# A change to a kernel

A Trainium2 kernel in raw Bass for eight cores. Each change is traced through the code before it is run; then its result is given, and at the end why.

## The reference

~~~python
import jax
import jax.numpy as jnp
from jax import lax
D_MODEL = 1024
BATCH = 8
SEQ = 4096
DEPTH = 1
EPS = 1e-6
N_MEM = 256
Q_BLOCK = 128
A_HEADS = 8
A_HEAD_DIM = 64
A_WIDTH = A_HEADS * A_HEAD_DIM
DILATED_BRANCHES = ((128, 1), (512, 4), (2048, 16))
B_HEADS = 4
B_NOPE = 128
B_ROPE = 64
B_V = 128
B_WIDTH = B_HEADS * B_V
Q_LORA = 384
KV_LORA = 256
ROPE_THETA = 10000.0
MIX_WIDTH = A_WIDTH + B_WIDTH
IN_SPLITS = (A_WIDTH, A_WIDTH, A_WIDTH, Q_LORA, KV_LORA, B_ROPE)
D_IN = sum(IN_SPLITS)
SPLIT_POINTS = tuple(sum(IN_SPLITS[:i + 1]) for i in range(len(IN_SPLITS) - 1))
M_HEADS = 4
M_HEAD_DIM = 128
M_WIDTH = M_HEADS * M_HEAD_DIM
D_FF = -(-8 * D_MODEL // (3 * 256)) * 256
def rms_norm(x, g):
    xf = x.astype(jnp.float32)
    y = xf * lax.rsqrt(jnp.mean(xf * xf, axis=-1, keepdims=True) + EPS)
    return (y * g.astype(jnp.float32)).astype(x.dtype)
def alibi_slopes(n):
    return 2.0 ** (-8.0 * jnp.arange(1, n + 1, dtype=jnp.float32) / n)
def apply_rope(t, cos, sin):
    tf = t.astype(jnp.float32)
    t1, t2 = jnp.split(tf, 2, axis=-1)
    return jnp.concatenate([t1 * cos - t2 * sin, t2 * cos + t1 * sin], axis=-1).astype(t.dtype)
def dilated_attention(q, k, v, positions):
    S = q.shape[1]
    scale = A_HEAD_DIM ** -0.5
    slopes = alibi_slopes(A_HEADS)
    def block(start):
        t = start + jnp.arange(Q_BLOCK)
        qb = lax.dynamic_slice_in_dim(q, start, Q_BLOCK, axis=1)
        pq = lax.dynamic_slice_in_dim(positions, start, Q_BLOCK, axis=1)
        outs, lses = [], []
        for window, dil in DILATED_BRANCHES:
            n = window // (2 * dil)
            offs = jnp.arange(-n, n + 1) * dil
            idx = t[:, None] + offs[None, :]
            valid = (idx >= 0) & (idx < S)
            idx = jnp.clip(idx, 0, S - 1)
            kg = k[:, idx]
            vg = v[:, idx]
            pk = positions[:, idx]
            dist = jnp.abs(pq[:, :, None] - pk).astype(jnp.float32)
            s = jnp.einsum('bqhd,bqkhd->bhqk', qb, kg).astype(jnp.float32) * scale
            s = s - slopes[None, :, None, None] * dist[:, None]
            s = jnp.where(valid[None, None], s, -jnp.inf)
            lse = jax.nn.logsumexp(s, axis=-1)
            p = jnp.exp(s - lse[..., None]).astype(v.dtype)
            outs.append(jnp.einsum('bhqk,bqkhd->bqhd', p, vg))
            lses.append(lse)
        alpha = jax.nn.softmax(jnp.stack(lses), axis=0)
        alpha = jnp.transpose(alpha, (0, 1, 3, 2))[..., None]
        o = jnp.sum(alpha * jnp.stack(outs).astype(jnp.float32), axis=0)
        return o.astype(q.dtype)
    starts = jnp.arange(S // Q_BLOCK) * Q_BLOCK
    o = lax.map(block, starts)
    return jnp.moveaxis(o, 0, 1).reshape(q.shape)
def dense_attention(q, k, v, scale):
    S = q.shape[1]
    def block(start):
        qb = lax.dynamic_slice_in_dim(q, start, Q_BLOCK, axis=1)
        s = jnp.einsum('bqhd,bkhd->bhqk', qb, k).astype(jnp.float32) * scale
        p = jax.nn.softmax(s, axis=-1).astype(v.dtype)
        return jnp.einsum('bhqk,bkhd->bqhd', p, v)
    starts = jnp.arange(S // Q_BLOCK) * Q_BLOCK
    o = lax.map(block, starts)
    return jnp.moveaxis(o, 0, 1).reshape(q.shape[:3] + (v.shape[-1],))
def setup_inputs(seed: int = 0) -> dict:
    key = jax.random.key(seed)
    ks = jax.random.split(key, 24)
    def dense(k, fan_in, fan_out):
        return jax.random.normal(k, (DEPTH, fan_in, fan_out), jnp.float32) * fan_in ** -0.5
    def gain(k, n):
        return 1.0 + 0.02 * jax.random.normal(k, (DEPTH, n), jnp.float32)
    x = jax.random.normal(ks[0], (BATCH, SEQ, D_MODEL), jnp.float32)
    mem = jax.random.normal(ks[1], (BATCH, N_MEM, D_MODEL), jnp.float32)
    offset = jax.random.randint(ks[2], (BATCH, 1), 0, 1024, dtype=jnp.int32)
    positions = jnp.arange(SEQ, dtype=jnp.int32)[None, :] + offset
    return {
        'x': x,
        'mem': mem,
        'positions': positions,
        'norm_mix': gain(ks[3], D_MODEL),
        'w_in': dense(ks[4], D_MODEL, D_IN),
        'q_norm': gain(ks[5], Q_LORA),
        'w_q_up': dense(ks[6], Q_LORA, B_HEADS * (B_NOPE + B_ROPE)),
        'kv_norm': gain(ks[7], KV_LORA),
        'w_kv_up': dense(ks[8], KV_LORA, B_HEADS * (B_NOPE + B_V)),
        'gout_a': gain(ks[9], A_WIDTH),
        'gout_b': gain(ks[10], B_WIDTH),
        'w_out': dense(ks[11], MIX_WIDTH, D_MODEL),
        'norm_mem_q': gain(ks[12], D_MODEL),
        'norm_mem_kv': gain(ks[13], D_MODEL),
        'w_mq': dense(ks[14], D_MODEL, M_WIDTH),
        'w_mkv': dense(ks[15], D_MODEL, 2 * M_WIDTH),
        'w_mo': dense(ks[16], M_WIDTH, D_MODEL),
        'norm_ffn': gain(ks[17], D_MODEL),
        'w_gate': dense(ks[18], D_MODEL, D_FF),
        'w_up': dense(ks[19], D_MODEL, D_FF),
        'w_down': dense(ks[20], D_FF, D_MODEL),
        'norm_final': 1.0 + 0.02 * jax.random.normal(ks[21], (D_MODEL,), jnp.float32),
    }
def reference(x, mem, positions, norm_mix, w_in, q_norm, w_q_up, kv_norm, w_kv_up,
              gout_a, gout_b, w_out, norm_mem_q, norm_mem_kv, w_mq, w_mkv, w_mo,
              norm_ffn, w_gate, w_up, w_down, norm_final):
    B, S = x.shape[0], x.shape[1]
    M = mem.shape[1]
    half = B_ROPE // 2
    inv_freq = ROPE_THETA ** (-jnp.arange(half, dtype=jnp.float32) / half)
    ang = positions.astype(jnp.float32)[..., None] * inv_freq
    cos, sin = jnp.cos(ang), jnp.sin(ang)
    for l in range(DEPTH):
        h = rms_norm(x, norm_mix[l])
        proj = h @ w_in[l]
        qa, ka, va, cq, ckv, kr = jnp.split(proj, SPLIT_POINTS, axis=-1)
        hs_a = (B, S, A_HEADS, A_HEAD_DIM)
        o_a = dilated_attention(qa.reshape(hs_a), ka.reshape(hs_a), va.reshape(hs_a), positions)
        o_a = o_a.reshape(B, S, A_WIDTH)
        qb = (rms_norm(cq, q_norm[l]) @ w_q_up[l]).reshape(B, S, B_HEADS, B_NOPE + B_ROPE)
        q_nope, q_pe = jnp.split(qb, [B_NOPE], axis=-1)
        q_pe = apply_rope(q_pe, cos[:, :, None, :], sin[:, :, None, :])
        kvb = (rms_norm(ckv, kv_norm[l]) @ w_kv_up[l]).reshape(B, S, B_HEADS, B_NOPE + B_V)
        k_nope, v_b = jnp.split(kvb, [B_NOPE], axis=-1)
        k_pe = apply_rope(kr, cos, sin)
        k_pe = jnp.broadcast_to(k_pe[:, :, None, :], (B, S, B_HEADS, B_ROPE))
        q_b = jnp.concatenate([q_nope, q_pe], axis=-1)
        k_b = jnp.concatenate([k_nope, k_pe], axis=-1)
        o_b = dense_attention(q_b, k_b, v_b, (B_NOPE + B_ROPE) ** -0.5).reshape(B, S, B_WIDTH)
        mixed = jnp.concatenate([rms_norm(o_a, gout_a[l]), rms_norm(o_b, gout_b[l])], axis=-1)
        x = x + mixed @ w_out[l]
        hq = rms_norm(x, norm_mem_q[l])
        mk = rms_norm(mem, norm_mem_kv[l])
        mq = (hq @ w_mq[l]).reshape(B, S, M_HEADS, M_HEAD_DIM)
        mkv = (mk @ w_mkv[l]).reshape(B, M, 2, M_HEADS, M_HEAD_DIM)
        mkk, mvv = mkv[:, :, 0], mkv[:, :, 1]
        s = jnp.einsum('bshd,bmhd->bhsm', mq, mkk).astype(jnp.float32) * M_HEAD_DIM ** -0.5
        p = jax.nn.softmax(s, axis=-1).astype(mvv.dtype)
        mo = jnp.einsum('bhsm,bmhd->bshd', p, mvv).reshape(B, S, M_WIDTH)
        x = x + mo @ w_mo[l]
        hf = rms_norm(x, norm_ffn[l])
        x = x + (jax.nn.silu(hf @ w_gate[l]) * (hf @ w_up[l])) @ w_down[l]
    return rms_norm(x, norm_final)
~~~

## The kernel

This version passes the check below. Parts that the changes do not touch are left out, as marked.

~~~python
import numpy as np
import concourse.bass as bass
import concourse.mybir as mybir
from concourse.bass_utils import run_bass_kernel_spmd
F32 = mybir.dt.float32
BF16 = mybir.dt.bfloat16
I32 = mybir.dt.int32
U8 = mybir.dt.uint8
ALU = mybir.AluOpType
AF = mybir.ActivationFunctionType
S = 4096
D = 1024
# ... lines 13 to 88 left out
def build():
# ... lines 90 to 94 left out
    pos = din("pos", [1, S], I32)
    posc = din("posc", [128, 1024], I32)
    posk_in = din("posk", [128, 96], I32)
# ... lines 98 to 130 left out
    def view(off, shape, dtype):
# ... lines 132 to 139 left out
        elif len(shape) == 4:
            ap = ap.rearrange("p (a b c) -> p a b c", a=shape[1], b=shape[2])
        return ap
    def bcast_row(t):
        return bass.AP(t.tensor, 0, [[0, 128], [1, t.shape[1]]])
# ... lines 145 to 153 left out
    ones32 = view(2880, [128, 128], F32)
    mkkT = view(3392, [128, 4, 256], BF16)
    mvv = view(5440, [128, 2, 4, 130], BF16)
    maskb = view(4160, [128, 3, 256], BF16)
    poski = view(5696, [128, 96], I32)
# ... lines 159 to 173 left out
    posi = view(8192 + 24576, [128, S], I32)
# ... lines 175 to 208 left out
    gkvb = view(92928, [128, D], F32)
# ... lines 210 to 214 left out
    gff = view(40960, [128, D], F32)
    gfi = view(45056, [128, D], F32)
    junk2 = view(49152, [128, D], BF16)
    wmq = view(51968, [128, 8, 512], BF16)
    wmo = view(60160, [128, 4, D], BF16)
    mix = view(68352, [128, 8, 512], BF16)
    hgF = view(76544, [128, 8, 512], BF16)
    gmq = view(84736, [128, D], F32)
    wof = view(88832, [128, D], F32)
    motok = view(88832, [128, 4, 512], BF16)
    xn2 = [view(o_, [128, D], BF16) for o_ in (92928, 94976, 88832, 90880)]
    sqm = [view(o_, [128, 512], BF16) for o_ in (97024, 114432)]
    X = [view(98048, [128, 4, D], F32), view(122624, [128, 4, D], F32)]
    th = [view(118528 + i * 2048, [128, 512], F32) for i in range(2)]
    wd = view(139008, [128, 22, D], BF16)
    hq = view(184064, [128, 8, 512], BF16)
    PT6 = view(184064, [128, 4, 1024], BF16)
    moT = view(184064, [128, 4, 512], BF16)
    actT = [view(o_ + i * 1024, [128, 512], BF16) for o_, n_ in ((192256, 12), (115456, 3), (204544, 7)) for i in range(n_)]
    TILES = ([("q", i) for i in range(4)] + [("k", i) for i in range(4)] + [("cq", i) for i in range(3)] + [("v", i) for i in range(4)]
             + [("ckv", i) for i in range(2)] + [("kr", i) for i in range(2)] + [("pe", i) for i in range(4)])
    COL0 = {"q": 0, "k": 512, "v": 1024, "cq": 1536, "ckv": 1920, "kr": 2176}
    def taken(R):
        b, (kind, i) = R // NTILE, TILES[R % NTILE]
        if kind in ("q", "k", "v"):
            return "tA" if i % 2 == 0 else "tD", 6 * b + {"q": 0, "k": 2, "v": 4}[kind] + i // 2 + 1
        if kind in ("cq", "ckv"):
            return "lsq", 5 * b + (i if kind == "cq" else 3 + i) + 1
        return "rpA" if i % 2 == 0 else "rpB", 3 * b + (0 if kind == "kr" else 1 + i // 2) + 1
    DISTS = [(L, g, blk, off) for L in range(3) for g in range(16) for blk, off in ((b_, GROUPS[L][g][2]) for b_ in GROUPS[L][g][0])]
    def dists_at(b, k):
        n = 14 if b >= 1 else 0
        return [(b - 1) * 14 + i for i in range(n) if i * NTILE // 14 == k and (b - 1) * 14 + i < len(DISTS)]
    SLOTS = []
    for q in range(16):
        for kt in range(32):
            if q % 8 > 0 and kt == 6:
                SLOTS.append((q - 1, None))
            SLOTS.append((q, kt))
        if q % 8 == 7:
            SLOTS.append((q, None))
    SLOT_OF = {key: i for i, key in enumerate(SLOTS)}
    sems = {}
    def sem(name):
        if name not in sems:
            sems[name] = nc.alloc_semaphore(name)
        return sems[name]
    def sync(e):
        for t in range(2):
            e.dma_start(out=xt[t], in_=tokens(x, t)).then_inc(sem("xt%d" % t), 16)
        e.dma_start(out=cst_s, in_=cst).then_inc(sem("cst"), 16)
        for t in range(2, 4):
            e.dma_start(out=xt[t], in_=tokens(x, t)).then_inc(sem("xt%d" % t), 16)
# ... lines 268 to 275 stand in the diff
                e.dma_start(out=xt[tt], in_=tokens(x, 4 * b + tt)).then_inc(sem("xt%d" % tt), 16)
        def load_cs(b):
            if b >= 1:
                e.wait_ge(sem("rope"), 3 * b)
            for h in range(2):
                e.dma_start(out=cs[h * 64:h * 64 + 64, :, :], in_=cs_d[:, :, blk512(b)].rearrange("t p n -> p t n")).then_inc(sem("cs%d" % h), 16)
        def load_qk(p):
            if p >= 2:
                e.wait_ge(sem("S"), 48 * (p - 1))
            e.dma_start(out=kT[p % 2], in_=k_d[:, p, :]).then_inc(sem("qkT%d" % (p % 2)), 16)
            e.dma_start(out=qT[p % 2], in_=q_d[:, p, :]).then_inc(sem("qkT%d" % (p % 2)), 16)
        def load_v(p, o):
            n, L = 3 * p + o, DORDER[o]
            if n >= 3:
                e.wait_ge(sem("bank"), 8 * (n - 2))
            A = (16, 4, 1)[L]
            src = v_d[:, p * 128:(p + 1) * 128].rearrange("(a j i) c -> a i j c", a=A, j=32)
            for a in range(A):
                w = 128 // A
                e.dma_start(out=Vt[L][a * w:(a + 1) * w, :, :], in_=src[a]).then_inc(sem("V%d" % L), 16)
        load_x(1)
        for n, src, kind, row in ((1, ang[3], 1, 0), (2, ang[2], 1, 32), (3, ang[4], 0, 0), (3, ang[4], 0, 32)):
            e.wait_ge(sem("trig"), n)
            for c in range(4):
# ... lines 300 to 305 stand in the diff
            e.wait_ge(sem("tD"), 6 * b + 2)
            e.dma_start(out=q_d[:, :, blk512(b)], in_=qst[i]).then_inc(sem("qst%d" % i), 16)
            e.wait_ge(sem("tA"), 6 * b + 4)
            e.wait_ge(sem("tD"), 6 * b + 4)
            e.dma_start(out=k_d[:, :, blk512(b)], in_=kst[i]).then_inc(sem("kst%d" % i), 16)
            if b == 7:
                for n in ("qst", "kst"):
                    for i_ in range(2):
                        e.wait_ge(sem("%s%d" % (n, i_)), 64)
                e.wait_ge(sem("xn"), 32)
                load_qk(0)
            if b + 2 < 8:
                load_x(b + 2)
            e.wait_ge(sem("tA"), 6 * b + 6)
            e.wait_ge(sem("tD"), 6 * b + 6)
            e.dma_start(out=v_d[b * 512:(b + 1) * 512, :].rearrange("(t p) c -> p t c", p=128), in_=vst[i]).then_inc(sem("vst%d" % i), 16)
            if b == 7:
                for i_ in range(2):
                    e.wait_ge(sem("vst%d" % i_), 64)
                e.wait_ge(sem("pj"), 7 * NTILE)
                load_v(0, 0)
            e.wait_ge(sem("lat"), 5 * b + 5)
            e.wait_ge(sem("rope"), 3 * b + 3)
            e.dma_start(out=lat_d[:, :, blk512(b)], in_=lst[i]).then_inc(sem("lst%d" % i), 16)
            if b + 1 < 8:
                load_cs(b + 1)
        for i in range(2):
            e.wait_ge(sem("lst%d" % i), 64)
        def store_oa(p, c):
            e.wait_ge(sem("on"), 4 * p + c + 1)
            cc = slice(c * 1024, (c + 1) * 1024)
            e.dma_start(out=oa_d[:, p, cc], in_=oast[c]).then_inc(sem("oas%d" % c), 16)
        e.wait_ge(sem("pj"), 8 * NTILE)
        load_v(0, 1)
        e.wait_ge(sem("dabs"), len(DISTS))
        load_v(0, 2)
        e.wait_ge(sem("rope"), 24)
        e.wait_ge(sem("lat"), 40)
        e.wait_ge(sem("lss"), 40)
        load_qk(1)
        for p in range(4):
            if p == 3:
                e.wait_ge(sem("S"), 144)
                for b in range(4):
                    bs = slice(b * 1024, (b + 1) * 1024)
                    e.dma_start(out=ckvnT[:, :, bs], in_=lat_d[:, 3:5, bs]).then_inc(sem("lat%d" % b), 16)
            if p >= 1:
                store_oa(p - 1, 0)
            if p < 3:
                load_v(p + 1, 0)
            if p >= 1:
                store_oa(p - 1, 1)
                store_oa(p - 1, 2)
# ... lines 359 to 379 left out
        e.dma_start(out=gkvb, in_=bcast_row(g_memkv)).then_inc(sem("gkvb"), 16)
# ... lines 381 to 394 left out
        for q in range(16):
            if q == 8:
                e.wait_ge(sem("mkv"), 6)
            if q == 10:
                e.wait_ge(sem("obs0"), 80)
                load_mix(0)
                load_x2(0)
                e.dma_start(out=gmq, in_=bcast_row(g_memq)).then_inc(sem("gmq"), 16)
            if q >= 8:
                if q > 8:
                    e.wait_ge(sem("wog"), q - 8)
                e.dma_start(out=wof, in_=w_out[:, q - 8, :]).then_inc(sem("wof"), 16)
            e.wait_ge(sem("ob"), q + 1)
            e.dma_start(out=ob_d[:, 2 * (q // 8):2 * (q // 8) + 2, blk512(q % 8)], in_=obst[q % 2]).then_inc(sem("obs%d" % (q % 2)), 16)
        e.wait_ge(sem("PV5"), 256)
        e.wait_ge(sem("wbf"), 48)
        load_x2(1)
        e.dma_start(out=wd, in_=wd_bf).then_inc(sem("wd"), 16)
        for gt, src in ((gff, g_ffn), (gfi, g_fin)):
            e.dma_start(out=gt, in_=bcast_row(src)).then_inc(sem("gains"), 16)
        for i in range(2):
            e.wait_ge(sem("obs%d" % i), 128)
        load_mix(1)
        for g in range(8):
            if g >= 1:
                store(g - 1)
                if g + 1 < 8:
                    load_x2(g + 1)
            if g + 2 < 8:
                load_mix(g + 2)
        store(7)
        for tt in range(4):
            e.wait_ge(sem("st%d" % tt), 16 * 8)
    def gpsimd(e):
        for i, (a, n) in enumerate(((0, 256), (256, 256), (512, 512), (1536, 640), (2176, 256), (1024, 512))):
            e.dma_start(out=wi[:, :, a:a + n], in_=w_in[:, :, a:a + n]).then_inc(sem("wi%d" % i), 16)
        for hp in range(2):
            e.dma_start(out=wpe[:, :, hp * 256:(hp + 1) * 256], in_=w_qup[:, :, hp * 512 + 256:hp * 512 + 512]).then_inc(sem("wpe"), 16)
        for p in range(4):
            e.wait_ge(sem("qkT%d" % (p % 2)), 32 * (p // 2 + 1))
            if p >= 1:
                e.wait_ge(sem("S"), 48 * (p - 1) + 32)
            else:
                e.wait_ge(sem("pj"), 8 * NTILE)
            e.tensor_copy(out=kL[1].rearrange("p (j s i) -> p j s i", s=4, i=32), in_=kT[p % 2].rearrange("p (s j i) -> p j s i", s=4, j=32)).then_inc(sem("kL1"), 1)
            if p >= 1:
                e.wait_ge(sem("S"), 48 * p)
            else:
                e.wait_ge(sem("dabs"), len(DISTS))
            e.tensor_copy(out=kL[0].rearrange("p (j r i) -> p j r i", r=16, i=8), in_=kT[p % 2].rearrange("p (r j i) -> p j r i", r=16, j=32)).then_inc(sem("kL0"), 1)
        e.wait_ge(sem("S"), 176)
        for hp in range(2):
            e.dma_start(out=wq[hp], in_=w_qup[:, :, hp * 512:hp * 512 + 256]).then_inc(sem("wup"), 16)
# ... lines 448 to 453 stand in the diff
        e.wait_ge(sem("mkv"), 6)
        e.dma_start(out=wmq, in_=w_mq).then_inc(sem("wm"), 16)
        e.dma_start(out=wmo, in_=w_mo).then_inc(sem("wm"), 16)
        for c in range(8):
            e.wait_ge(sem("wof"), 16 * (c + 1))
            e.tensor_scalar(out=wo[:, c, :], in0=wof, scalar1=gc[:, 5 + c:6 + c], scalar2=None, op0=ALU.mult).then_inc(sem("wog"), 1)
        e.wait_ge(sem("wbf"), 48)
        for J in range(176):
            if J >= 3:
                e.wait_ge(sem("up"), J - 2)
            e.dma_start(out=wgu[J % 3][:, 0, :, :], in_=wg_bf[:, J % 22, :, :]).then_inc(sem("wgu%d" % (J % 3)), 16)
            e.dma_start(out=wgu[J % 3][:, 1, :, :], in_=wu_bf[:, J % 22, :, :]).then_inc(sem("wgu%d" % (J % 3)), 16)
    def tensor(e):
        def transposes(t):
            e.wait_ge(sem("xn"), t + 1)
            if t >= 2:
                e.wait_ge(sem("hT"), t - 1)
            for c in range(8):
                ins = e.transpose(out=psT[t % 2][:, c, :], in_=xn[t % 4][:, c * 128:(c + 1) * 128], identity=ident)
            ins.then_inc(sem("xtr"), 1)
        def sums(b, i):
            li, first, last = (0, 0, 2) if i < 3 else (1, 3, 4)
            e.wait_ge(sem("lsq"), 5 * b + i + 1)
            if b == 0 and i == 0:
                e.wait_ge(sem("const"), 2)
            if i == first and b >= 1:
                e.wait_ge(sem("lln"), 2 * (b - 1) + li + 1)
            e.matmul(out=ps[6 + li], lhsT=ones, rhs=sqs[(5 * b + i) % 2], start=(i == first), stop=(i == last)).then_inc(sem("lss"), 1)
        e.wait_ge(sem("const"), 1)
        for t in range(4):
            transposes(t)
        for b in range(8):
            e.wait_ge(sem("hT"), 4 * b + 4)
            for k, (kind, i) in enumerate(TILES):
                R = NTILE * b + k
                if R >= 4:
                    e.wait_ge(sem(taken(R - 4)[0]), taken(R - 4)[1])
                bank = ps[2 + R % 4]
                if b == 0 and (kind, i) in (("q", 0), ("q", 2), ("k", 0), ("cq", 0), ("kr", 0), ("v", 0)):
                    e.wait_ge(sem("wi%d" % (("q", 0), ("q", 2), ("k", 0), ("cq", 0), ("kr", 0), ("v", 0)).index((kind, i))), 16)
                if kind == "pe":
                    if i == 0:
                        e.wait_ge(sem("lat"), 5 * b + 3)
                    if b == 0 and i == 0:
                        e.wait_ge(sem("wpe"), 32)
                    for c in range(3):
                        ins = e.matmul(out=bank, lhsT=wpe[:, c, i * 128:(i + 1) * 128], rhs=lst[b % 2][:, c, :], start=(c == 0), stop=(c == 2))
                elif kind == "v":
                    for c in range(8):
                        ins = e.matmul(out=bank, lhsT=hT[b % 2][:, c, i * 128:(i + 1) * 128], rhs=wi[:, c, 1024:1536], start=(c == 0), stop=(c == 7))
                else:
                    c0 = COL0[kind] + i * 128
                    for c in range(8):
# ... lines 507 to 514 left out
        def scores(p, o, g):
# ... lines 516 to 519 left out
            elif G == 1:
# ... lines 521 to 535 left out
        def products(p, o, g):
# ... lines 537 to 540 left out
            for gg, j, col, n, bank, bcol, first, last in STEPS[L][g]:
# ... lines 542 to 544 left out
                elif first and N == 0:
                    for R in (8 * NTILE - 2, 8 * NTILE - 1):
                        e.wait_ge(sem(taken(R)[0]), taken(R)[1])
                elif first:
# ... lines 549 to 569 left out
        def bank_of(k):
            if k >= 4:
                e.wait_ge(sem("eA" if k % 2 == 0 else "eD"), (k - 4) // 2 + 1)
            elif k == 2:
# ... lines 574 to 602 left out
        def D5(q):
# ... lines 604 to 606 left out
            for i in range(2):
                ins = e.matmul(out=ps[2 * (sl % 3) + i], lhsT=ones32, rhs=accH[:, i * 512:(i + 1) * 512], start=True, stop=True)
# ... lines 609 to 638 left out
        for hp in range(2):
# ... lines 640 to 685 left out
        def front(n, k):
# ... lines 687 to 730 left out
            if 35 <= k < 39:
# ... lines 732 to 736 left out
                for hp in range(2):
                    for i in range(2):
                        for mc in range(2):
                            ins = e.matmul(out=ps[4 + 2 * (tt % 2) + hp][:, i * 130:i * 130 + 129],
                                           lhsT=PT6[:, 2 * hp + i, mc * 512 + tt * 128:mc * 512 + tt * 128 + 128], rhs=mvv[:, mc, 2 * hp + i, 0:129],
# ... lines 742 to 766 left out
            if 52 <= k < 56:
# ... lines 768 to 771 left out
                elif tt == 3:
                    e.wait_ge(sem("r2"), 4 * n + 4)
                elif g >= 0:
# ... lines 775 to 778 left out
        def ffn(g, k):
# ... lines 780 to 789 left out
            elif k < 44:
                if j >= 2:
                    e.wait_ge(sem("h1"), J - 1)
                elif j == 1 and g + 1 < 8:
# ... lines 794 to 797 left out
            else:
                q, part = (k - 44) // 2, k % 2
                tt, half = q // 2, q % 2
                if part == 0:
                    if q >= 2:
                        e.wait_ge(sem("y2"), 8 * g + q - 1)
                    elif q == 0 and g + 1 < 8:
# ... lines 805 to 821 left out
    def scalar(e):
# ... lines 823 to 908 left out
                    i = 16 * o + g
                    if p > 0 and i in (2, 8, 14, 20):
                        log_of_sums(p - 1, (i - 2) // 6)
                    if p > 0 and i in (4, 10, 16, 22):
                        reciprocals_a(p - 1, (i - 4) // 6)
        def out_of_bank(k, dst, src):
            e.wait_ge(sem("uq"), k + 1)
            e.copy(out=dst, in_=src).then_inc(sem("eA"), 1)
        def numerators(q):
            e.wait_ge(sem("PV5"), 16 * (q + 1))
            if q >= 1:
                e.wait_ge(sem("ob"), q)
            e.copy(out=num5, in_=psum[:, 3072:4096]).then_inc(sem("nc5"), 1)
        def reciprocals(q):
            sl = SLOT_OF[q, None]
            e.wait_ge(sem("den5"), q + 1)
            if q >= 1:
                e.wait_ge(sem("ob"), q)
            e.activation(out=rec5, in_=psum[:, sl % 3 * 1024:sl % 3 * 1024 + 1024], func=AF.Ln).then_inc(sem("P5"), 1)
            e.wait_ge(sem("P5"), sl + 1)
            e.activation(out=rec5, in_=rec5, func=AF.Exp, scale=-1.0).then_inc(sem("rec5"), 1)
        for hp in range(2):
            for qb in range(8):
                k = 48 * hp + 2 * qb
                out_of_bank(k, qn[0][:, blk512(qb)], ps[RAWB[k % 4]])
                if hp == 0 and qb % 4 == 1:
                    log_of_sums(3, qb // 4)
                if hp == 0 and qb % 4 == 3:
                    reciprocals_a(3, qb // 4)
            for qb in range(8):
                k = 48 * hp + 16 + 4 * qb
                out_of_bank(k, qn[1][:, blk512(qb)], ps[RAWB[k % 4]])
                if hp == 0 and qb in (0, 3):
                    log_of_sums(3, 2 + qb // 3)
                if hp == 0 and qb in (1, 4):
                    reciprocals_a(3, 2 + qb // 4)
                out_of_bank(k + 2, vtok[:, 4 * qb:4 * qb + 2, :], ps[RAWB[(k + 2) % 4]].rearrange("p (a b) -> p a b", a=2))
            if hp == 0:
                e.wait_ge(sem("on"), 16)
            else:
                for mt in range(2):
                    e.wait_ge(sem("mtr"), mt + 1)
                    e.copy(out=mkT[:, :, mt * 128:(mt + 1) * 128], in_=psT[4 + mt]).then_inc(sem("mkT"), 1)
            for q in range(hp * 8, hp * 8 + 8):
                for kt in range(32):
                    if kt == 6 and q % 8 > 0:
                        reciprocals(q - 1)
                    G = q * 16 + kt // 2
                    e.wait_ge(sem("S5"), 32 * q + kt + 1)
                    if G >= 3 and kt % 2 == 0:
                        e.wait_ge(sem("PV5"), G - 2)
                        e.wait_ge(sem("ad"), G - 2)
                    e.activation(out=PT5[G % 3][:, kt % 2, :], in_=psum[:, SLOT_OF[q, kt] % 3 * 1024:SLOT_OF[q, kt] % 3 * 1024 + 1024],
# ... lines 962 to 968 stand in the diff
                    e.activation(out=small[:, 8:10], in_=small[:, 8:10], func=AF.Exp, scale=-0.5).then_inc(sem("mrs"), 1)
            numerators(hp * 8 + 7)
            reciprocals(hp * 8 + 7)
        nsq = 0
        def square(src, col):
            nonlocal nsq
            if nsq >= 1:
                e.wait_ge(sem("sq"), nsq)
            e.activation(out=junk2, in_=src, func=AF.Square, accum_out=small[:, col:col + 1]).then_inc(sem("sq"), 1)
            nsq += 1
        def roots(col, name):
            e.wait_ge(sem("sq"), nsq)
            e.activation(out=small[:, col:col + 4], in_=small[:, col:col + 4], func=AF.Sqrt, bias=EPS, scale=1.0 / D).then_inc(sem(name), 1)
        def mix_square(n, c):
            e.wait_ge(sem("mix"), 32 * (n + 1))
            if 8 * n + c >= 2:
                e.wait_ge(sem("mss"), 8 * n + c - 1)
            e.activation(out=sqm[c % 2], in_=mix[:, c, :], func=AF.Square).then_inc(sem("msq"), 1)
        def mix_roots(n):
            e.wait_ge(sem("mss"), 8 * n + 8)
            e.activation(out=small[:, 32 * (n % 2):32 * (n % 2) + 8], in_=ps[3][:, 0:8], func=AF.Sqrt, bias=EPS, scale=1.0 / 512).then_inc(sem("rtm"), 1)
        def final_square(g, tt):
            e.wait_ge(sem("y2"), 8 * g + 2 * tt + 2)
            square(X[g % 2][:, tt, :], 32 * (g % 2) + 16 + tt)
        def front(n, k):
            b = 32 * (n % 2)
            if k in (11, 13, 15, 17):
                tt = (k - 11) // 2
                e.wait_ge(sem("r1"), 8 * n + 2 * tt + 2)
                square(X[n % 2][:, tt, :], b + 8 + tt)
            if k == 18:
                roots(b + 8, "rt1")
            if 22 <= k < 26:
                tt = k - 22
                e.wait_ge(sem("ntr"), 8 * n + tt + 1)
                if n == 0 and tt == 0:
                    e.wait_ge(sem("ob"), 16)
                e.copy(out=hq[:, :, tt * 128:(tt + 1) * 128], in_=psT[4 + tt]).then_inc(sem("hg"), 1)
            if 27 <= k < 31:
                h = k - 27
                e.wait_ge(sem("mq"), 4 * n + h + 1)
                e.copy(out=mqT[:, h, :], in_=ps[4 + h]).then_inc(sem("mqT"), 1)
            if 31 <= k < 35:
                h = k - 31
                e.wait_ge(sem("S6"), 4 * n + h + 1)
                e.activation(out=PT6[:, h, :], in_=psum[:, 2048 + 1024 * (h % 2):3072 + 1024 * (h % 2)], func=AF.Exp, scale=SC_M).then_inc(sem("P6"), 1)
            if 41 <= k < 43:
                i = k - 41
                e.wait_ge(sem("mtrn"), 2 * n + i + 1)
                e.copy(out=moT.rearrange("p h (t c) -> p t h c", t=4)[:, 2 * i:2 * i + 2, :, :],
                       in_=psT[4 + i].rearrange("p (t h) c -> p t h c", t=2)).then_inc(sem("moT"), 1)
            if 44 <= k < 52 and n + 1 < 8:
                mix_square(n + 1, k - 44)
# ... lines 1022 to 1053 left out
    def vector(e):
# ... lines 1055 to 1086 left out
        def angles(k):
# ... lines 1088 to 1095 left out
            elif k // 2 == 1:
                step(e.scalar_tensor_tensor(out=A, in0=B_, scalar=-2 * PI, in1=A, op0=ALU.mult, op1=ALU.add))
                step(e.tensor_scalar(out=B_, in0=A, scalar1=PI, scalar2=-2 * PI, op0=ALU.is_gt, op1=ALU.mult))
                step(e.tensor_tensor(out=A, in0=A, in1=B_, op=ALU.add))
            else:
                step(e.tensor_scalar(out=B_, in0=A, scalar1=-PI, scalar2=2 * PI, op0=ALU.is_lt, op1=ALU.mult))
                step(e.tensor_tensor(out=A, in0=A, in1=B_, op=ALU.add))
                step(e.tensor_scalar(out=A, in0=A, scalar1=3.14159, scalar2=-3.14159, op0=ALU.min, op1=ALU.max))
        def rotate(b, n, R, dst):
            N = 3 * b + n
            if N >= 1:
                e.wait_ge(sem("rope"), N)
            if n == 0:
                for h in range(2):
                    e.wait_ge(sem("cs%d" % h), 16 * (b + 1))
            e.wait_ge(sem("pj"), R + 1)
            e.tensor_tensor(out=TA_, in0=ps[2 + R % 4], in1=cs[:, 0, :], op=ALU.mult).then_inc(sem("rpA"), 1)
            e.wait_ge(sem("pj"), R + 2)
            e.tensor_tensor(out=TB_, in0=ps[2 + (R + 1) % 4], in1=cs[:, 1, :], op=ALU.mult).then_inc(sem("rpB"), 1)
            e.wait_ge(sem("rpA"), N + 1)
            e.wait_ge(sem("rpB"), N + 1)
            e.tensor_tensor(out=dst, in0=TA_, in1=TB_, op=ALU.add).then_inc(sem("rope"), 1)
        def latent(b, i):
            li = 0 if i < 3 else 1
            e.wait_ge(sem("lrs"), 2 * b + li + 1)
            e.wait_ge(sem("lcp"), 5 * b + i + 1)
            e.scalar_tensor_tensor(out=lst[b % 2][:, i, :], in0=lst[b % 2][:, i, :], scalar=gc[:, i:i + 1], in1=rstd1,
                                   op0=ALU.mult, op1=ALU.mult).then_inc(sem("lat"), 1)
        e.wait_ge(sem("cst"), 16)
        c0(e.tensor_copy(out=ident, in_=cst_s[:, 0:128]))
        c0(e.memset(ones, 1.0))
        for t in range(4):
            square_sums(t)
        c0(e.tensor_copy(out=maskb.rearrange("p a b -> p (a b)"), in_=cst_s[:, 128:896]))
        for h in range(8):
            c0(e.tensor_scalar(out=negsl[:, h, :], in0=cst_s[:, 0:128], scalar1=-8.0 * A_SLOPES[h], scalar2=None, op0=ALU.mult))
        for t in range(4):
            normed(t)
        late = []
        for b in range(8):
            for k, (kind, i) in enumerate(TILES):
                R = NTILE * b + k
                if b < 7 and k < 4:
                    square_sums(4 * (b + 1) + k)
                if kind in ("q", "k", "v") and i % 2 == 1:
                    e.wait_ge(sem("pj"), R + 1)
                    if i == 1 and b >= 2:
                        e.wait_ge(sem("%sst%d" % (kind, b % 2)), 16 * (b // 2))
                    e.tensor_copy(out={"q": qst, "k": kst, "v": vst}[kind][b % 2][:, i, :], in_=ps[2 + R % 4]).then_inc(sem("tD"), 1)
                for n in late:
                    dmask(n)
                late = dists_at(b, k)
                if b < 7 and 6 <= k < 10:
# ... lines 1149 to 1155 stand in the diff
                    e.wait_ge(sem("const"), 12)
                    c0(e.tensor_scalar(out=negposk, in0=poskf, scalar1=-1.0, scalar2=None, op0=ALU.mult))
                if k == 12:
                    for i_ in range(3):
                        latent(b, i_)
                if k == 18:
                    rotate(b, 0, R - 1, lst[b % 2][:, 5, :])
                    for i_ in (3, 4):
                        latent(b, i_)
                if k in (20, 22):
                    rotate(b, (k - 18) // 2, R - 1, lst[b % 2][:, 5 + (k - 18) // 2, :])
        def take_bank(p, o, bank):
            N, L = 24 * p + 8 * o + bank, DORDER[o]
            nu = (64, 16, 4)[L]
            e.wait_ge(sem("bank"), N + 1)
            if bank == 0 and o > 0:
                e.wait_ge(sem("ev"), N)
            for w in range(2):
                src = ps[4 + 2 * (N % 2) + w]
                if L == 2:
                    dst = acc[p % 2][:, w, bank * 512:(bank + 1) * 512]
                else:
                    dst = units(acc[p % 2][:, w, :], L, bank * 8 // nu, bank * 8 % nu, 8)
                    src = in_units(src, L)
                if o == 0:
                    ins = e.tensor_copy(out=dst, in_=src)
                else:
                    ins = e.tensor_tensor(out=dst, in0=dst, in1=src, op=ALU.add)
            ins.then_inc(sem("ev"), 1)
        def merged(p, c):
            e.wait_ge(sem("rec"), 4 * p + c + 1)
            if p >= 1:
                e.wait_ge(sem("oas%d" % c), 16 * p)
            e.tensor_tensor(out=oast[c], in0=acc[p % 2][:, 0, c * 1024:(c + 1) * 1024], in1=recA,
                            op=ALU.mult).then_inc(sem("on"), 1)
        for p in range(4):
            for o in range(3):
                for bank in range(8):
                    i = 8 * o + bank
                    if p >= 2 and i == 0:
                        e.wait_ge(sem("on"), 4 * (p - 1))
                    if p == 1 and i == 0:
                        for n in ("qst", "kst", "vst"):
                            for i_ in range(2):
                                e.wait_ge(sem("%s%d" % (n, i_)), 64)
                        e.wait_ge(sem("lst0"), 64)
                    take_bank(p, o, bank)
                    if p > 0 and i in (2, 5, 8, 11):
                        merged(p - 1, (i - 2) // 3)
        def out_of_bank(k, dst, src):
            e.wait_ge(sem("uq"), k + 1)
            e.tensor_copy(out=dst, in_=src).then_inc(sem("eD"), 1)
        def normalise(q):
            e.wait_ge(sem("rec5"), q + 1)
            e.wait_ge(sem("nc5"), q + 1)
            if q >= 2:
                e.wait_ge(sem("obs%d" % (q % 2)), 16 * (q // 2))
            e.tensor_tensor(out=obst[q % 2], in0=num5.rearrange("p (a b) -> p a b", a=2),
                            in1=rec5.rearrange("p (a b) -> p a b", a=2), op=ALU.mult).then_inc(sem("ob"), 1)
        def memory_sums():
            e.memset(ones32, 1.0)
            e.memset(mvv[:, :, :, 128:129], 1.0)
            e.wait_ge(sem("memx"), 32)
            for mt in range(2):
                if mt == 1:
                    e.wait_ge(sem("msum"), 1)
                e.scalar_tensor_tensor(out=junkm, in0=xm[mt], scalar=1.0, in1=xm[mt], op0=ALU.mult, op1=ALU.mult,
                                       accum_out=small[:, 8 + mt:9 + mt]).then_inc(sem("msum"), 1)
        def memory_norm():
            e.wait_ge(sem("mrs"), 1)
            e.wait_ge(sem("gkvb"), 16)
            for mt in range(2):
                e.scalar_tensor_tensor(out=xnm[mt], in0=xm[mt], scalar=small[:, 8 + mt:9 + mt], in1=gkvb, op0=ALU.mult, op1=ALU.mult).then_inc(sem("mxn"), 1)
        for hp in range(2):
            for qb in range(8):
                k = 48 * hp + 2 * qb + 1
                out_of_bank(k, kn[0][:, blk512(qb)], ps[RAWB[k % 4]])
                if hp == 0 and qb % 4 == 3:
                    merged(3, qb // 4)
            for qb in range(8):
                k = 48 * hp + 16 + 4 * qb + 1
                out_of_bank(k, kn[1][:, blk512(qb)], ps[RAWB[k % 4]])
                if hp == 0 and qb in (1, 4):
                    merged(3, 2 + qb // 4)
                out_of_bank(k + 2, vtok[:, 4 * qb + 2:4 * qb + 4, :], ps[RAWB[(k + 2) % 4]].rearrange("p (a b) -> p a b", a=2))
            if hp == 0:
                e.wait_ge(sem("on"), 16)
            else:
                for h in range(4):
                    e.wait_ge(sem("mk"), h + 1)
                    e.tensor_copy(out=mkkT[:, h, :], in_=ps[2 + h][:, 0:256]).then_inc(sem("mkv"), 1)
                for mt in range(2):
                    e.wait_ge(sem("mk"), 5 + mt)
                    e.tensor_copy(out=mvv[:, mt, :, 0:128], in_=ps[2 + mt].rearrange("p (h c) -> p h c", h=4)).then_inc(sem("mkv"), 1)
            for q in range(hp * 8, hp * 8 + 8):
                for g in range(16):
                    G = q * 16 + g
                    e.wait_ge(sem("P5"), SLOT_OF[q, 2 * g + 1] + 1)
                    if g == 0:
                        if q >= 1:
                            e.wait_ge(sem("ah"), q)
                        e.tensor_copy(out=accD, in_=PT5[G % 3].rearrange("p a b -> p (a b)")).then_inc(sem("ad"), 1)
                    else:
                        e.wait_ge(sem("ad"), G)
# ... lines 1260 to 1268 stand in the diff
                    e.wait_ge(sem("den5"), q)
                e.tensor_tensor(out=accH, in0=accD[:, 0:1024], in1=accD[:, 1024:2048], op=ALU.add).then_inc(sem("ah"), 1)
            normalise(hp * 8 + 7)
        def inverse(name, count, col, width, done):
            e.wait_ge(sem(name), count)
            e.reciprocal(out=small[:, col:col + width], in_=small[:, col:col + width]).then_inc(sem(done), 1)
            e.wait_ge(sem(done), count)
        def normed(n, i, tt, col, gain):
            e.scalar_tensor_tensor(out=xn2[tt], in0=X[n % 2][:, tt, :], scalar=small[:, col + tt:col + tt + 1], in1=gain,
                                   op0=ALU.mult, op1=ALU.mult).then_inc(sem("pre"), 1)
        def front(n, k):
            b = 32 * (n % 2)
            if k == 1:
                inverse("rtm", n + 1, b, 8, "rcm")
            if 9 <= k < 17:
                tt, w = (k - 9) // 2, (k - 9) % 2
                e.wait_ge(sem("o1"), 8 * n + 2 * tt + w + 1)
                if w == 0:
                    e.wait_ge(sem("xl%d" % (n % 2)), 64 * (n // 2 + 1))
                else:
                    e.wait_ge(sem("r1"), 8 * n + 2 * tt + 1)
                e.scalar_tensor_tensor(out=X[n % 2][:, tt, :], in0=psum[:, 2048 + 1024 * w:3072 + 1024 * w], scalar=small[:, b + 2 * tt + w:b + 2 * tt + w + 1],
                                       in1=X[n % 2][:, tt, :], op0=ALU.mult, op1=ALU.add).then_inc(sem("r1"), 1)
            if 19 <= k < 23:
                if k == 19:
                    inverse("rt1", n + 1, b + 8, 4, "rc1")
                    e.wait_ge(sem("r1"), 8 * n + 8)
                    e.wait_ge(sem("gmq"), 16)
                    if n >= 1:
                        e.wait_ge(sem("ntr"), 8 * n)
                normed(n, 0, k - 19, b + 8, gmq)
            if 36 <= k < 40:
                tt = k - 36
                N = 4 * n + tt
                e.wait_ge(sem("PV6"), N + 1)
                for hp in range(2):
                    src = ps[4 + 2 * (tt % 2) + hp][:, 0:260].rearrange("p (i c) -> p i c", i=2)
                    rc = small[:, b + 20 + 4 * (tt % 2) + 2 * hp:b + 22 + 4 * (tt % 2) + 2 * hp]
                    if N >= 2:
                        e.wait_ge(sem("mo"), N - 1)
                    e.reciprocal(out=rc.rearrange("p (i c) -> p i c", i=2), in_=src[:, :, 128:129]).then_inc(sem("rco"), 1)
                for hp in range(2):
                    src = ps[4 + 2 * (tt % 2) + hp]
                    e.wait_ge(sem("rco"), 2 * N + hp + 1)
                    for i in range(2):
                        c0 = b + 20 + 4 * (tt % 2) + 2 * hp + i
                        ins = e.tensor_scalar(out=motok[:, tt, (2 * hp + i) * 128:(2 * hp + i + 1) * 128], in0=src[:, i * 130:i * 130 + 128],
                                              scalar1=small[:, c0:c0 + 1], scalar2=None, op0=ALU.mult)
                ins.then_inc(sem("mo"), 1)
            if k in (44, 45, 47, 48):
                tt = (44, 45, 47, 48).index(k)
                base = (6, 4, 0, 4)[tt] * 512
# ... lines 1321 to 1341 left out
        for g in range(-1, 8):
            for k in range(60):
                if g >= 0 and k < 44:
# ... lines 1345 to 1349 left out
                    else:
# ... lines 1351 to 1354 left out
                        elif k == 1:
# ... lines 1356 to 1385 left out
def prep_inputs(inputs):
# ... lines 1387 to 1423 left out
    for b in range(NCORES):
# ... lines 1425 to 1430 left out
        m['pos'] = np.ascontiguousarray(pb)
# ... lines 1432 to 1442 left out
~~~

## The check

Each version is built for the chip and then run in the instruction-level simulator with its race detector on. The run must end, and the outputs must be finite and agree with the reference within bounds. A version can fail by a data race, a semaphore race, a deadlock, NaN or inf, wrong values, a read of memory that it has not written, or a refusal by the build. The simulator fills memory that was never written with NaN and refuses most reads of bytes that still belong to an earlier tile.

## Change 1, to the kernel above

~~~diff
--- before.py
+++ after.py
@@ -268,8 +268,6 @@
         e.dma_start(out=gmix, in_=bcast_row(g_mix)).then_inc(sem("gmix"), 16)
         e.dma_start(out=gc, in_=gcols).then_inc(sem("gc"), 16)
         e.dma_start(out=angp, in_=posc).then_inc(sem("posc"), 16)
-        e.dma_start(out=posi, in_=bcast_row(pos)).then_inc(sem("posi"), 16)
-        e.dma_start(out=poski, in_=posk_in).then_inc(sem("posi"), 16)
         def load_x(b):
             for tt in range(4):
                 e.wait_ge(sem("xn"), 4 * (b - 1) + tt + 1)
@@ -300,6 +298,8 @@
                 e.dma_start(out=cs_d[kind, row:row + 32, c * 1024:(c + 1) * 1024], in_=src[c * 32:(c + 1) * 32, :]).then_inc(sem("csd"), 16)
         e.wait_ge(sem("csd"), 256)
         load_cs(0)
+        e.dma_start(out=posi, in_=bcast_row(pos)).then_inc(sem("posi"), 16)
+        e.dma_start(out=poski, in_=posk_in).then_inc(sem("posi"), 16)
         for b in range(8):
             i = b % 2
             e.wait_ge(sem("tA"), 6 * b + 2)
@@ -448,6 +448,7 @@
             e.dma_start(out=wkv[hp], in_=w_kvup[:, :, hp * 512:(hp + 1) * 512]).then_inc(sem("wup"), 16)
         e.wait_ge(sem("S"), 192)
         e.dma_start(out=wmkv, in_=w_mkv).then_inc(sem("wmkv"), 16)
+        e.wait_ge(sem("gkvb"), 16)
         for dst, src in ((wg_bf, w_gate), (wu_bf, w_up)):
             e.dma_start(out=dst.rearrange("p j c f -> (p j) (c f)"), in_=src.rearrange("p j c f -> (p j) (c f)")).then_inc(sem("wbf"), 16)
         e.dma_start(out=wd_bf.rearrange("p j f -> (p j) f"), in_=w_down.rearrange("p j f -> (p j) f")).then_inc(sem("wbf"), 16)
@@ -962,7 +963,7 @@
                                  func=AF.Exp, scale=SC_B).then_inc(sem("P5"), 1)
                     if kt == 1 and q % 8 > 0:
                         numerators(q - 1)
-                if hp == 0 and q == 1:
+                if hp == 0 and q == 5:
                     e.wait_ge(sem("msum"), 2)
                     e.activation(out=small[:, 8:10], in_=small[:, 8:10], func=AF.Ln, bias=EPS, scale=1.0 / D).then_inc(sem("mrl"), 1)
                     e.wait_ge(sem("mrl"), 1)
@@ -1149,7 +1150,7 @@
                     normed(4 * (b + 1) + k - 6)
                 if b == 0 and k < 6:
                     angles((0, 2, 4, 1, 3, 5)[k])
-                if b == 0 and k == 10:
+                if b == 0 and k == 21:
                     e.wait_ge(sem("posi"), 32)
                     c0(e.tensor_copy(out=poskf, in_=poski))
                     c0(e.tensor_copy(out=posq, in_=posi))
@@ -1260,9 +1261,9 @@
                         e.tensor_tensor(out=accD, in0=accD, in1=PT5[G % 3].rearrange("p a b -> p (a b)"), op=ALU.add).then_inc(sem("ad"), 1)
                     if g == 5 and q % 8 > 0:
                         normalise(q - 1)
-                    if q == 0 and g == 8:
+                    if q == 4 and g == 8:
                         memory_sums()
-                    if q == 3 and g == 8:
+                    if q == 7 and g == 8:
                         memory_norm()
                 e.wait_ge(sem("ad"), 16 * (q + 1))
                 if q >= 1:
~~~

### Trace

1. Hunks in order.
 - Sync: the `posi` and `poski` loads leave the start of the queue.
 - Sync: the same two loads reappear after `load_cs(0)`; semaphore `posi` still totals 32.
 - GpSimd: `wait_ge(sem("gkvb"), 16)` is added before the weight copies into `wg_bf`, `wu_bf`, `wd_bf`.
 - Scalar: the Ln/Exp on `small[:, 8:10]` moves from the end of q=1 to the end of q=5 (`msum`, `mrl`, `mrs`).
 - Vector: the `poskf`/`posq`/`negposk` group moves from b=0, k=10 to k=21.
 - Vector: `memory_sums()` moves from q=0 to q=4 and `memory_norm()` from q=3 to q=7, both at g=8.

2. Can the late `posi` load deadlock? Sync reaches it after `trig` 1..3 and `csd` 256. The loop has 4 entries of 4 pieces, so 16 DMAs of 16 give 256. `trig` derives from `angles`, which Vector issues at b=0, k<6. Vector already needs `cs%d` 16 at k=18 through `rotate`, and that load directly precedes `posi` on Sync. Vector's wait at k=21 therefore depends on nothing later than itself in the printed lines.

3. Is k=21 a real trip and early enough? TILES has 4+4+3+4+2+2+4 = 23 entries, so k runs 0..22. `dists_at` returns work only for b>=1, after k=21 of b=0. Const counts: ident 1, ones 2, maskb 3, eight negsl to 11, poskf 12, posq 13, negposk 14. `wait_ge(sem("const"), 12)` still covers poskf. Scalar's own wait on `const` is left out, so its exact place is not judged.

4. Does `posi` land on live bytes? It spans 32768..49152. The same bytes were being filled from the kernel's start before, and they are now read eleven tiles later but still before the b=1 distances. No printed writer falls in that gap.

5. The added `gkvb` wait: Sync increments it with `e.dma_start(out=gkvb, ...)`, issued before its q loop. The 16 comes from one DMA. The lines just before it are left out; no printed wait there needs `wbf`.

6. Memory statistics chain: Vector's `msum` reaches 2 at q=4, g=8; Scalar waits `msum` 2 after q=5's kt loop; Vector waits `mrs` 1 at q=7, g=8. The order is forward at each link. `mxn` comes at q=7, and the `mtr` and `mk` uses printed are in hp=1, which begins after q=7. This part closes.

7. What else does `memory_sums()` do? Its first line is `e.memset(ones32, 1.0)`. The reader is in D5: `e.matmul(out=ps[2 * (sl % 3) + i], lhsT=ones32, rhs=accH[...])`. SLOTS puts (q-1, None) before kt=6 of each q with q%8>0, so D5(0) falls inside q=1, D5(1) in q=2, D5(2) in q=3 and D5(3) in q=4.

8. When is the memset relative to D5(0)? Before the change it was at q=0, g=8, ahead of `ah` reaching 1. Now it is at q=4, g=8. At q=1, g=5 Vector runs `normalise(0)`, which waits `rec5` 1; Scalar increments that only after `wait_ge(sem("den5"), q + 1)`, which is D5(0)'s result. Hence D5(0) must finish before Vector can reach q=4. The same holds for D5(3): `normalise(3)` at q=4, g=5 precedes g=8. Four denominator matmuls certainly run before the fill, on every schedule, and the order is forced, so this is neither a race nor a deadlock.

9. What do the bytes 2880..3392 hold then? No other printed line has the name `ones32` as its output; `ones` is a different name. negsl is declared in omitted lines. Its apparent size is 8 x 128 bf16 = 2048 bytes, and 2048 below maskb at 4160 is 2112; head 3 would then start at 2112 + 768 = 2880 exactly. That placement is an inference from spacing. Under it, the fp32 view holds negative diagonal values `-8.0 * A_SLOPES[h]` and zeros.

10. Consequence: `accH` sums exponentials, so it is positive; with such weights the denominators are negative or tiny negative. Scalar then does `activation(out=rec5, ..., func=AF.Ln)`, and Ln of a negative number is NaN. Exp with scale -1 carries it into `rec5`, and `normalise` into `obst` and `ob_d`. If the bytes had instead never been written, the simulator's NaN fill would reach the same matmul, with an unwritten read as the report.

11. Weighing: the position moves and the memory chain appear sound. The certain fault is D5(0..3) using `ones32` before its memset. Stale negative slopes through Ln make NaN the leading forecast, ahead of an unwritten-memory read and then finite wrong values.

Verdict before the run: it produces NaN or inf (chance of passing: 4 in 100).

### Result

The version produced NaN or inf.

~~~text
NonfiniteError: dt.float32@psum_set+2048:[[4096, 128], [1, 1024]]_acted has 32768 nan elements, 25%
~~~

## Trying a fix

Steps 7 and 8 found it. `D5(0)` takes slot 38, and 38 % 3 = 2 gives the message's offset 2048; Scalar's Ln there yields 32768 NaN of 131072. The `ones32` fill must return to q=0, g=8, ahead of `ah` 1; the memory sums can stay at q=4.

~~~diff
--- before.py
+++ after.py
@@ -1215,5 +1215,4 @@
                             in1=rec5.rearrange("p (a b) -> p a b", a=2), op=ALU.mult).then_inc(sem("ob"), 1)
         def memory_sums():
-            e.memset(ones32, 1.0)
             e.memset(mvv[:, :, :, 128:129], 1.0)
             e.wait_ge(sem("memx"), 32)
@@ -1262,4 +1261,6 @@
                     if g == 5 and q % 8 > 0:
                         normalise(q - 1)
+                    if q == 0 and g == 8:
+                        e.memset(ones32, 1.0)
                     if q == 4 and g == 8:
                         memory_sums()
~~~

The fill regains its old place on Vector, before `accH` of q=0 is made, so every `D5` should read ones. No semaphore count changes, and the `mvv` fill still precedes its readers. The remaining risk is what the NaN stop hid: a left-out Tensor or Sync wait on `mxn` or `msum` before q=7, or a buffer of the memory chain reused between q=1 and q=7. The printed chain closes, so a pass is likely. Chance of passing: 84 in 100.

The patched version failed with a data race.

~~~text
RaceCondition: Single-core race (core 0)
WRITE(arena) without proper synchronization with prior op READ(arena) that updates oas3 to 64, but this WRITE only waited on oas3 >= 48. The prior op is SDMA packets on HWDGE queue of SP (qSPDynamicHW) engines 0,1,2,3,4,5,6,7,8,9,10,11,12,13,14,15 (#220 on engine 0).
Prior Instruction I-414 :  SP DMACopy out=[dt.bfloat16@oa_d_set+15360:[[16384, 128], [1, 1024]]] in=[dt.bfloat16@arena_set+102272:[[105984, 128], [1, 1024]]] queue=qSPDynamicHW mode=Copy oob_is_err=True cce_op=AluOpType.bypass single_packet=False ant_dge_precooked=True  update:S[oas3]+=16
Current Instruction I-6154 : DVE TensorTensor out=[dt.bfloat16@arena_set+102272:[[105984, 128], [1, 1024]]] in=[dt.float32@arena_set+46016:[[52992, 128], [1, 1024]], dt.float32@arena_set+44992:[[52992, 128], [1, 1024]]] op=AluOpType.mult  update:S[ob]++1
~~~

### A second try, on top of the first

The NaN is gone, so the first cause and patch held; the run shows a second fault it hid. I-414 is Sync's fourth store from `oast[3]`, taking `oas3` from 48 to 64. I-6154, which increments `ob`, is the multiply in `normalise`; its `obst` output starts at the same arena element 102272. Vector's own last wait on `oas3`, in `merged(3, 3)`, asks only 48. Previously `memory_sums()` waited `memx` 32 at q=0, g=8, before `normalise(0)`. Sync likely waits `oas3` 64 in a left-out line ahead of those loads, which ordered the write. Moving that call to q=4 removed the cover. Vector needs the stores' counts before its first `obst` write. Four direct waits at the old place supply them for every `oast` buffer, and leave the `memx` wait and sums at q=4.

~~~diff
--- before.py
+++ after.py
@@ -1262,4 +1262,6 @@
                         normalise(q - 1)
                     if q == 0 and g == 8:
+                        for c in range(4):
+                            e.wait_ge(sem("oas%d" % c), 64)
                         e.memset(ones32, 1.0)
                     if q == 4 and g == 8:
~~~

Each `oas` semaphore gets four increments of 16, so 64 is the full count and covers the store's reads. These stores need only `on` 13 to 16, already given by `merged(3, ...)`, so no new cycle appears in printed lines. `accH` and both `obst` halves now follow them, and Scalar inherits the order through `ad`. What remains is another ordering that the early `memx` or `gkvb` wait carried, or a left-out wait on the memory chain. Chance of passing: 82 in 100.

The patched version passed the check.

The run confirms the restored `ones32` fill and the added order; the patched version was not run on a chip. It cures both faults, but orders more than the message shows is needed: only `oas3` was reported, and `normalise(0)` comes at q=1, g=5. The earlier Sync wait is a guess at left-out lines. "need only `on`" is too narrow: Sync also issues in queue order. The first try's "must return to q=0, g=8" is too strong: the fill only has to come before the `ah` increment of q=0 and after the last use of the bytes it overwrites.

## Why change 1 failed

A constant that another engine reads must be written before its first reader. `normalise(0)` at q=1, g=5 waits for `rec5`, hence for `den5`, so D5(0) had to run before the moved fill. Before the change the fill stood at q=0, g=8, ahead of the `ah` increment of q=0. What the older bytes held is not printed, and the offset alone does not single out q=0: `(1, None)`, `(2, None)` and `(3, None)` are slots 71, 104 and 137, also 2 modulo 3.

The second fault has its own rule: a compute engine may rewrite a buffer that a DMA reads only once it is ordered after that DMA's completion, as by that DMA's full completion count, waited for directly or through another engine's wait. The Trainium skill's page on DMA explains why only the full count shows that every DMA engine has finished. The `memx` wait at q=0 likely carried that order for `obst`.

The code settles that a chip would be harmed by the late fill: its denominators would use the same unfilled weights. No chip run is shown.

The trace in hindsight. The forecast was right. Steps 7 and 8 decided it, by following `ones32` through D5 and `normalise(0)`.

Step 8 is false in "Four denominator matmuls": D5(0) to D5(3) hold two each under `for i in range(2)`, so eight.

Steps 9 and 10 guessed old negsl bytes from left-out views. Step 10's negative denominators follow from that placement, but the placement does not fit the result: it puts a negative diagonal value in every one of the 128 weight columns, so all rows would be NaN, against the message's 25%. Even under that placement, step 9's "negative diagonal values `-8.0 * A_SLOPES[h]` and zeros" is false for the even rows: their bf16 value falls in the low half of an fp32 word and reads as a tiny negative number. Step 3's Scalar `const` wait stays unseen.

Steps 6 and 11 called the memory chain sound and did not weigh that the move also takes the `memx` wait of `memory_sums()` from before `normalise(0)`. The first try kept that gap, and its run showed the race on `obst`; the patched version closes it with the `oas` waits.

To carry over. When a helper is moved later in an engine's program, check each write inside it, constant fills included, against the first reader of that buffer on other engines, not only the chain the helper is named for. Check its waits too: later writes on that engine may have relied on them.
